# A change to a kernel

A Trainium2 kernel in Tile for eight cores. Each change is traced through the code before it is run; then its result is given, and at the end why.

## The inputs

From the reference program:

~~~python
D_MODEL = 1024
BATCH = 1
SEQ = 1024
DEPTH = 1
D_A = 512
D_B = 512
N_HEADS = 8
HEAD_DIM = 64
D_C = N_HEADS * HEAD_DIM
CONV_WIDTH = 31
CHUNK = 128
N_GROUPS_B = 4
GROUP_DIM_B = D_B // N_GROUPS_B
Q_BLOCK = 128
N_BRANCHES = 3
EPS = 1e-6
SPLIT_SIZES = (N_BRANCHES * D_MODEL, 2 * D_A, D_A, 2 * D_B, D_B, D_C, D_C, D_C, D_C, N_HEADS)
N_IN = N_BRANCHES * D_MODEL + 3 * D_A + 3 * D_B + 4 * D_C + N_HEADS
kernel_name = "hybrid_gated_conformer_gmlp_fox"
_first_inputs = setup_float32
_narrow_inputs = setup_float32
~~~

The reference program's inputs, by name, type and shape, before any split over the cores:

~~~text
x: bfloat16 [1, 1024, 1024]
norm_g: bfloat16 [1, 1024]
w_in: bfloat16 [1, 1024, 8200]
b_gate: bfloat16 [1, 3072]
conv_w: bfloat16 [1, 31, 512]
conv_b: bfloat16 [1, 512]
conv_norm_g: bfloat16 [1, 512]
conv_norm_b: bfloat16 [1, 512]
w_a: bfloat16 [1, 512, 1024]
gmlp_norm_g: bfloat16 [1, 512]
w_s: bfloat16 [1, 4, 128, 128]
b_s: bfloat16 [1, 4, 128]
w_b: bfloat16 [1, 512, 1024]
q_norm_g: bfloat16 [1, 64]
k_norm_g: bfloat16 [1, 64]
b_f: bfloat16 [1, 8]
w_c: bfloat16 [1, 512, 1024]
w_out: bfloat16 [1, 1024, 1024]
~~~

## The kernel

This version passes the check below.

~~~python
import numpy as np
import ml_dtypes
import concourse.bass as bass
import concourse.tile as tile
from concourse import mybir
from concourse.libnrt import (
    PhysicalAddress,
    get_dma_mask_from_physical,
    logical_to_physical_core_id,
)
BF = mybir.dt.bfloat16
F32 = mybir.dt.float32
I32 = mybir.dt.int32
ALU = mybir.AluOpType
ACTF = mybir.ActivationFunctionType
AX = mybir.AxisListType
EPS = 1e-6
NEG = -1e30
ALL = ("core_a", "core_b", "hbm")
GROUPS = [list(range(8))]
LNEXP = "natural_log_exp_and_others"
EXPTANH = "exp_and_others"
_W = dict(I4=32, J0=36, J1=36, J2=36, J3=36, D4=4, D12=4, MS=128, MT=128, TRI=128, BLK=128, IND=4, UP=64)
_OFF = {}
_o = 0
for _n, _w in _W.items():
    _OFF[_n] = _o
    _o += _w
C_END = _o
C_SPLIT = _OFF["MS"]
def input_shard_spec():
    return {
        "x": (None, ALL, None),
        "conv_w": (None, None, ALL),
        "conv_b": (None, ALL),
        "conv_norm_g": (None, ALL),
        "conv_norm_b": (None, ALL),
        "gmlp_norm_g": (None, ALL),
        "w_a": (None, None, ALL),
        "w_b": (None, None, ALL),
        "w_c": (None, None, ALL),
        "w_s": (None, ("core_a", "core_b"), None, None),
        "b_s": (None, ("core_a", "core_b"), None),
        "b_f": (None, ALL),
    }
def _constants():
    c = np.zeros((128, C_END), np.float32)
    p = np.arange(128)[:, None]
    f = np.arange(128)[None, :]
    def put(n, a):
        c[:, _OFF[n]:_OFF[n] + _W[n]] = a
    put("MS", np.where(f > p, NEG, 0.0))
    put("MT", np.where(f < p, NEG, 0.0))
    put("TRI", p <= f)
    put("BLK", (p // 64 == f // 64) / 64.0)
    put("I4", (p % 32) == np.arange(32)[None, :])
    sh = np.arange(36)[None, :] // 4
    po = np.arange(36)[None, :] % 4
    for pi in range(4):
        put("J%d" % pi, 0.5 * (p == 30 - 4 * sh + pi - po) * (p <= 30))
    put("IND", (p // 32) == np.arange(4)[None, :])
    put("D4", (p < 4) * (p == np.arange(4)[None, :]))
    put("D12", (p < 12) * (p // 3 == np.arange(4)[None, :]))
    a = np.arange(8)
    put("UP", np.broadcast_to((a[None, :] < a[:, None]).reshape(1, 64), (128, 64)))
    return c.astype(ml_dtypes.bfloat16)
class _InOrder:
    def __init__(self, tc, eng):
        self._tc, self._eng, self._last = tc, eng, None
    def chain(self, ins):
        if self._last is not None:
            self._tc.add_manual_dep(
                ins, self._last.name,
                mybir.DependencyInfo(mybir.DependencyClass.NoSync, mybir.DependencyReason.SCHED_ONLY),
                reason="engine order")
        self._last = ins
    def __getattr__(self, name):
        fn = getattr(self._eng, name)
        def call(*a, **k):
            r = fn(*a, **k)
            self.chain(r.ins)
            return r
        return call
def _sync(tc, later, earlier, why):
    tc.add_manual_dep(
        later.ins, earlier.ins.name,
        mybir.DependencyInfo(mybir.DependencyClass.Sync, mybir.DependencyReason.DATA),
        reason=why,
    )
def kernel(tc, ins, outs):
    with tc.sbuf_pool(name="sb", bufs=1) as sb, tc.psum_pool(name="pw", bufs=4) as pw, \
            tc.psum_pool(name="pn", bufs=4) as pn:
        _body(tc, ins, outs, sb, pw, pn)
def _body(tc, ins, outs, sb, pw, pn):
    nc = tc.nc
    V, S, G, T, SP = (_InOrder(tc, e) for e in (nc.vector, nc.scalar, nc.gpsimd, nc.tensor, nc.sync))
    out = outs[0]
    w_in = ins["w_in"][0]
    def st(name, shape, dt=BF):
        return sb.tile(shape, dt, name=name, tag=name)
    def psw():
        return pw.tile([128, 512], F32, name="psw", tag="psw")
    def psn():
        return pn.tile([128, 512], F32, name="psn", tag="psn")
    mm = T.matmul
    xs = st("xs", [128, 1024])
    S.dma_start(out=xs[:, 0:512], in_=ins["x"][0, :, 0:512])
    S.dma_start(out=xs[:, 512:1024], in_=ins["x"][0, :, 512:1024])
    pid = nc.sync.partition_id()
    idt = st("idt", [128, 128])
    V.memset(idt[:], 0.0)
    G.affine_select(out=idt[:], in_=idt[:], compare_op=ALU.not_equal, fill=1.0, base=0, pattern=[[-1, 128]], channel_multiplier=1)
    ident = idt[:]
    ngr = st("ngr", [8, 128])
    S.dma_start(out=ngr[:], in_=ins["norm_g"][0].rearrange("(k p) -> k p", p=128))
    S.preload_act_table_set(LNEXP)
    def wload(dst, off, n):
        return SP.dma_start(
            out=dst, in_=w_in[:, bass.ds(off + pid * n, n)].rearrange("(k p) c -> p k c", p=128))
    def sec(s):
        return 3072 + 512 * s
    U_, G_, ZA, UB, VB, ZB, Q_, K_, VV, CZ = range(10)
    w_qk = st("w_qk", [128, 8, 128])
    w_vv = st("w_vv", [128, 8, 129])
    w_ug = st("w_ug", [128, 8, 128])
    w_zz = st("w_zz", [128, 8, 128])
    w_uc = st("w_uc", [128, 8, 128])
    w_g = st("w_g", [128, 8, 3, 128])
    wload(w_ug[:, :, 0:64], sec(U_), 64)
    wload(w_ug[:, :, 64:128], sec(G_), 64)
    wfr = st("wfr", [128, 8])
    SP.dma_start(out=wfr[:], in_=w_in[bass.ds(pid * 128, 128), 8192:8200])
    wload(w_vv[:, :, 0:64], sec(VB), 64)
    wload(w_vv[:, :, 64:128], sec(VV), 64)
    cst = st("cst", [128, C_END])
    consts = nc.inline_tensor(_constants(), name="consts")
    def C(n, rows=slice(0, 128)):
        return cst[rows, _OFF[n]:_OFF[n] + _W[n]]
    par = st("par", [128, 12])
    for i, n in enumerate(("conv_b", "conv_norm_g", "conv_norm_b")):
        for g in range(2):
            SP.dma_start(out=par[:, 2 * i + g:2 * i + g + 1], in_=ins[n][0:1, 32 * g:32 * g + 32].to_broadcast([4, 32]))
    SP.dma_start(out=par[:, 6:7], in_=ins["gmlp_norm_g"][0:1, :].to_broadcast([2, 64]))
    SP.dma_start(out=par[0:64, 7:8], in_=ins["q_norm_g"][0].rearrange("(c u) -> c u", u=1))
    SP.dma_start(out=par[64:128, 7:8], in_=ins["k_norm_g"][0].rearrange("(c u) -> c u", u=1))
    SP.dma_start(out=par[:, 8:9], in_=ins["b_f"][0:1, :].to_broadcast([128, 1]))
    SP.dma_start(out=par[:, 9:12], in_=ins["b_gate"][0].rearrange("(g c p) -> g c p", g=3, p=128)[
        :, bass.ds(pid, 1), :].rearrange("g c p -> p (g c)"))
    hT = st("hT", [128, 8, 1024])
    wfT = st("wfT", [128, 8, 1])
    vall = st("vall", [128, 8, 8], F32)
    call = st("call", [128, 8, 16], F32)
    exA = [st("exA%d" % c, [128, 8, 256]) for c in range(2)]
    exB = [st("exB%d" % c, [128, 8, 256]) for c in range(2)]
    exC = [st("exC%d" % c, [128, 8, 256]) for c in range(2)]
    mr = [st("mr%d" % i, [128, 8, n]) for i, n in enumerate((64, 32, 32))]
    ev = [st("ev%d" % o, [128, 8, 256]) for o in range(4)]
    warm = st("warm", [128, 512])
    V.memset(warm[:], 0.0)
    ones = st("ones", [128, 128])
    V.memset(ones[:], 1.0)
    qx = st("qx", [128, 1024])
    kx = st("kx", [128, 1024])
    V.memset(qx[64:96, :], 0.0)
    V.memset(qx[64:76, :], 1.0)
    epsc = st("epsc", [128, 1], F32)
    V.memset(epsc[:], EPS)
    mhalf = st("mhalf", [128, 8], F32)
    V.memset(mhalf[:], -0.5)
    shared = [hT[:], wfT[:], vall[:], call[:], ] + [t[:] for t in exA + exB + exC + mr + ev]
    with tc.collective(replica_groups=GROUPS, shared_outs=shared, sems=23) as cc:
        sem = list(cc.sems)
        nsem = [0]
        def new_sem():
            nsem[0] += 1
            return sem[nsem[0] - 1]
        class Batch:
            def __init__(self):
                self.sem, self.inc, self.acq = new_sem(), 0, []
            def send(self, dst, src, acq, **kw):
                self.inc += cc.remote_dma_broadcast_einops(dst, src, remote_sem=self.sem, **kw)
                self.acq.append(acq)
                trig = cc.last_trigger
                G.chain(trig.ins)
                return trig
            def done(self):
                cc.wait_inc(self.sem, self.inc, acquire=self.acq)
        def send(dst, src, acq, **kw):
            b = Batch()
            trig = b.send(dst, src, acq, **kw)
            b.done()
            return trig
        wps = psn()
        def warmup(n, wps=wps):
            for _ in range(n):
                mm(wps[:], lhsT=warm[:, 0:128], rhs=warm[:], start=True, stop=True)
        warmup(5)
        ssa = st("ssa", [128, 3], F32)
        junk = st("junk", [128, 1024])
        V.tensor_tensor_reduce(out=junk[:, 0:512], in0=xs[:, 0:512], in1=xs[:, 0:512], scale=1.0 / 1024,
                               scalar=EPS, op0=ALU.mult, op1=ALU.add, accum_out=ssa[:, 1:2])
        S.activation(out=junk[:, 704:1024], in_=xs[:, 704:1024], func=ACTF.Square, accum_out=ssa[:, 0:1])
        V.tensor_tensor_reduce(out=junk[:, 512:704], in0=xs[:, 512:704], in1=xs[:, 512:704], scale=1.0 / 1024,
                               scalar=ssa[:, 1:2], op0=ALU.mult, op1=ALU.add, accum_out=ssa[:, 2:3])
        rl = st("rl", [128, 1], F32)
        rx = st("rx", [128, 1])
        ng = st("ng", [128, 8], F32)
        tps = [psw(), psw()]
        ngp = psn()
        for k in range(8):
            mm(tps[k // 4][:, (k % 4) * 128:(k % 4) * 128 + 128], lhsT=xs[:, k * 128:(k + 1) * 128], rhs=ident, start=True, stop=True)
            if k == 1:
                mm(ngp[:, 0:8], lhsT=ngr[:], rhs=idt[0:8, 0:8], start=True, stop=True)
        xT = st("xT", [128, 1024])
        V.tensor_copy(xT[:, 0:256], tps[0][:, 0:256])
        V.tensor_copy(ng[:], ngp[:, 0:8])
        S.activation(out=rl[:], in_=ssa[:, 0:1], func=ACTF.Ln, scale=1.0 / 1024, bias=ssa[:, 2:3])
        S.activation(out=rx[:], in_=rl[:], func=ACTF.Exp, scale=-0.5)
        S.activation(out=xT[:, 256:512], in_=tps[0][:, 256:512], func=ACTF.Copy)
        S.activation(out=xT[:, 512:1024], in_=tps[1][:], func=ACTF.Copy)
        S.preload_act_table_set(EXPTANH)
        hTl = st("hTl", [128, 8, 128])
        rxb = psn()
        mm(rxb[:, 0:128], lhsT=rx[:].to_broadcast([128, 128]), rhs=ident, start=True, stop=True)
        trig = []
        send(wfT[:], wfr[:].unsqueeze(2), wfT[:], rearrange="R p S t -> S p R t")
        S.activation(out=w_vv[:, :, 128:129], in_=wfT[:], func=ACTF.Copy)
        def scaled(k, lo, hi):
            V.scalar_tensor_tensor(out=hTl[:, k, lo:hi], in0=xT[:, k * 128 + lo:k * 128 + hi], scalar=ng[:, k:k + 1],
                                   in1=rxb[:, lo:hi], op0=ALU.mult, op1=ALU.mult)
        for h in range(2):
            scaled(0, 64 * h, 64 * h + 64)
            bt = Batch()
            at = hT[:, 0, :].rearrange("p (r h t) -> p h r t", r=8, h=2)[:, h]
            trig.append(bt.send(at, hTl[:, 0, 64 * h:64 * h + 64], at, repeat="R p t -> S p R t"))
            bt.done()
        for k in range(1, 8):
            scaled(k, 0, 128)
            if k != 7:
                bt = Batch()
            trig.append(bt.send(hT[:, k, :].rearrange("p (r t) -> p r t", r=8), hTl[:, k, :], hT[:, k, :],
                                repeat="R p t -> S p R t"))
            if k != 6:
                bt.done()
        warmup(2)
        d = SP.dma_start(out=cst[:, 0:C_SPLIT], in_=consts[:, 0:C_SPLIT])
        _sync(tc, d, trig[5], "behind the gather of h")
        cw = st("cw", [31, 64])
        SP.dma_start(out=cw[:], in_=ins["conv_w"][0])
        wsr = st("wsr", [128, 128])
        SP.dma_start(out=wsr[:], in_=ins["w_s"][0, 0])
        wload(w_qk[:, :, 0:64], sec(Q_), 64)
        wload(w_qk[:, :, 64:128], sec(K_), 64)
        SP.dma_start(out=cst[:, C_SPLIT:], in_=consts[:, C_SPLIT:])
        bsb = st("bsb", [128, 128])
        SP.dma_start(out=bsb[:], in_=ins["b_s"][0].to_broadcast([128, 128]))
        wload(w_uc[:, :, 0:64], sec(UB), 64)
        wload(w_uc[:, :, 64:128], sec(CZ), 64)
        wload(w_zz[:, :, 0:64], sec(ZA), 64)
        wload(w_zz[:, :, 64:128], sec(ZB), 64)
        wload(w_g[:, :, 0, :], 0, 128)
        u_ps, g_ps = psw(), psw()
        vv_ps = [psn(), psn(), psw()]
        def by_phase(p, w, k, hs=(None,)):
            for hf_ in hs:
                for g in range(2):
                    for ph in range(4):
                        o = p[32 * ph:32 * ph + 32, 256 * g:256 * g + 256]
                        i_ = hT[:, k, ph:1024:4]
                        if hf_ is not None:
                            o, i_ = (v.rearrange("p (r h q) -> p h r q", r=8, h=2)[:, hf_] for v in (o, i_))
                        mm(o, lhsT=w[:, k, 32 * g:32 * g + 32], rhs=i_,
                           start=(k == 0 and g == 0 and not hf_), stop=(k == 7 and g == 1))
        def by_half(p, w, k):
            for h in range(2):
                mm(p[64 * h:64 * h + 64, :], lhsT=w[:, k, :], rhs=hT[:, k, h * 512:(h + 1) * 512],
                   start=(k == 0), stop=(k == 7))
        def first_ug(ks):
            for k in ks:
                for hs in (((0,), (1,)) if k == 0 else ((None,),)):
                    by_phase(g_ps, w_ug[:, :, 64:128], k, hs)
                    by_phase(u_ps, w_ug[:, :, 0:64], k, hs)
        def first_vv(ks):
            for k in ks:
                for t in range(8):
                    mm(vv_ps[t // 3][:, (t % 3) * 129:(t % 3) * 129 + 129], lhsT=hT[:, k, t * 128:(t + 1) * 128],
                       rhs=w_vv[:, k, :], start=(k == 0 and t % 3 == 0), stop=(k == 7 and t in (2, 5, 7)))
        first_ug((0,))
        first_vv((0, 1))
        first_ug((1, 2))
        first_vv((2, 3))
        first_ug((3, 4))
        first_vv((4, 5, 6, 7))
        prm = psn()
        mm(prm[:, 128:256], lhsT=wsr[:], rhs=ident, start=True, stop=True)
        for pi in range(4):
            for g in range(2):
                mm(prm[32 * pi:32 * pi + 32, 36 * g:36 * g + 36], lhsT=cw[:, 32 * g:32 * g + 32],
                   rhs=C("J%d" % pi, slice(0, 31)), start=True, stop=True)
        cwt = st("cwt", [128, 72])
        V.tensor_copy(cwt[:], prm[:, 0:72])
        wsT = st("wsT", [128, 128])
        pf = st("pf", [128, 12], F32)
        V.tensor_copy(pf[:], par[:])
        hf = st("hf", [128, 12], F32)
        V.tensor_scalar(out=hf[:], in0=pf[:], scalar1=0.5, scalar2=None, op0=ALU.mult)
        hq = st("hq", [128, 1], F32)
        V.tensor_scalar(out=hq[:], in0=pf[:, 7:8], scalar1=0.125, scalar2=None, op0=ALU.mult)
        gng = pf[:, 6:7]
        d12 = st("d12", [12, 4], F32)
        G.tensor_copy(d12[:], C("D12", slice(0, 12)))
        dg = st("dg", [128, 72, 32])
        G.tensor_tensor(out=dg[:], in0=cwt[:].unsqueeze(2).to_broadcast([128, 72, 32]),
                        in1=C("I4").unsqueeze(1).to_broadcast([128, 72, 32]), op=ALU.mult)
        app = st("app", [128, 2, 264])
        G.memset(app[:, :, 0:8], 0.0)
        vx = st("vx", [128, 8, 65])
        G.memset(vx[:, :, 64:65], 1.0)
        G.memset(kx[64:96, :], 0.0)
        G.memset(kx[96:100, :], 1.0)
        msw = st("msw", [128, 512])
        G.memset(msw[:, 0:512], 0.0)
        G.tensor_copy(msw[:, 384:512], C("MS"))
        first_ug((5, 6, 7))
        vb = st("vb", [128, 8, 64])
        vsq = st("vsq", [128, 8, 64], F32)
        fx = st("fx", [128, 8], F32)
        pvs = []
        for b in range(3):
            n = 3 if b < 2 else 2
            pvs.append((vv_ps[b][:, 0:n * 129].rearrange("p (t c) -> p t c", c=129), slice(3 * b, 3 * b + n)))
        for pv, tt in pvs:
            V.tensor_scalar(out=fx[:, tt], in0=pv[:, :, 128], scalar1=pf[:, 8:9], scalar2=None, op0=ALU.add)
        fa = st("fa", [128, 8], F32)
        fe = st("fe", [128, 8], F32)
        fl = st("fl", [128, 8], F32)
        V.scalar_tensor_tensor(out=fa[:], in0=fx[:], scalar=-1.0, in1=fx[:], op0=ALU.mult, op1=ALU.max)
        tg = st("tg", [128, 2, 256])
        S.activation(out=tg[:], in_=g_ps[:].rearrange("p (g q) -> p g q", g=2), func=ACTF.Tanh, scale=0.5)
        V.scalar_tensor_tensor(out=app[:, :, 8:264], in0=tg[:], scalar=1.0, in1=u_ps[:].rearrange("p (g q) -> p g q", g=2),
                               op0=ALU.add, op1=ALU.mult)
        S.preload_act_table_set(LNEXP)
        S.activation(out=fe[:], in_=fa[:], func=ACTF.Exp, scale=-1.0)
        S.activation(out=fl[:], in_=fe[:], func=ACTF.Ln, bias=1.0)
        for pv, tt in pvs:
            V.tensor_copy(vb[:, tt, :], pv[:, :, 0:64])
        for pv, tt in pvs:
            S.activation(out=vsq[:, tt, :], in_=pv[:, :, 0:64], func=ACTF.Square)
        l2 = st("l2", [128, 2, 8], F32)
        lr = st("lr", [128, 2, 8], F32)
        l3 = st("l3", [128, 3, 2, 8])
        lfm = st("lfm", [128, 8, 8], F32)
        V.scalar_tensor_tensor(out=l2[:, 0, :], in0=fx[:], scalar=0.0, in1=fl[:], op0=ALU.min, op1=ALU.subtract)
        V.tensor_tensor(out=lfm[:], in0=l2[:, 0, :].unsqueeze(1).to_broadcast([128, 8, 8]),
                        in1=C("UP").rearrange("p (j i) -> p j i", i=8), op=ALU.mult)
        V.tensor_reduce(out=l2[:, 1, :], in_=lfm[:], axis=AX.X, op=ALU.add)
        V.tensor_copy(l3[:, 0], l2[:])
        V.tensor_tensor(out=lr[:], in0=l2[:], in1=l3[:, 0], op=ALU.subtract)
        V.tensor_copy(l3[:, 1], lr[:])
        V.tensor_tensor(out=l3[:, 2], in0=lr[:], in1=l3[:, 1], op=ALU.subtract)
        V.tensor_tensor(out=wsT[:], in0=prm[:, 128:256], in1=C("TRI"), op=ALU.mult)
        vst = st("vst", [128, 8], F32)
        V.tensor_reduce(out=vst[:], in_=vsq[:], axis=AX.X, op=ALU.add)
        tv = send(vall[:], vst[:], vall[:], repeat="R p f -> S p R f")
        for pv, tt in pvs:
            S.activation(out=vx[:, tt, 0:64], in_=pv[:, :, 64:128], func=ACTF.Copy)
        qk_ps = [psw(), psw()]
        for h in range(2):
            for k in range(8):
                mm(qk_ps[h][:], lhsT=w_qk[:, k, :], rhs=hT[:, k, h * 512:(h + 1) * 512], start=(k == 0), stop=(k == 7))
        sqk = st("sqk", [128, 1024])
        rqk = st("rqk", [128, 1024], F32)
        for h in range(2):
            S.activation(out=sqk[:, h * 512:(h + 1) * 512], in_=qk_ps[h][:], func=ACTF.Square)
        cps2 = psn()
        def conv(ss):
            for i in ss:
                g, s = divmod(i, 9)
                mm(cps2[:, 256 * g:256 * g + 256], lhsT=dg[:, 36 * g + 4 * s:36 * g + 4 * s + 4, :].rearrange("p j c -> p (j c)"),
                   rhs=app[:, g, 8 - s:264 - s], start=(s == 0), stop=(s == 8))
        conv(range(0, 6))
        cps = psn()
        for i in range(3):
            mm(cps[:, 0:8], lhsT=C("TRI"), rhs=l3[:, i, 0, :], start=(i == 0), stop=False)
        for i in range(3):
            mm(cps[:, 0:8], lhsT=ones[:], rhs=l3[:, i, 1, :], start=False, stop=(i == 2))
        ssp = [psn(), psn()]
        conv(range(6, 9))
        mm(ssp[0][:], lhsT=C("BLK"), rhs=sqk[:, 0:512], start=True, stop=True)
        conv(range(9, 12))
        mm(ssp[1][:], lhsT=C("BLK"), rhs=sqk[:, 512:1024], start=True, stop=True)
        for h in range(2):
            S.activation(out=rqk[:, h * 512:(h + 1) * 512], in_=ssp[h][:], func=ACTF.Ln, bias=epsc[:])
            S.activation(out=rqk[:, h * 512:(h + 1) * 512], in_=rqk[:, h * 512:(h + 1) * 512], func=ACTF.Exp, scale=-0.5)
        cd = st("cd", [128, 8, 3])
        c2 = st("c2", [128, 8], F32)
        V.tensor_scalar(out=cd[:, :, 0], in0=cps[:, 0:8], scalar1=-1.0, scalar2=None, op0=ALU.mult)
        V.scalar_tensor_tensor(out=c2[:], in0=cps[:, 0:8], scalar=-1.0, in1=cd[:, :, 0], op0=ALU.mult, op1=ALU.subtract)
        V.tensor_copy(cd[:, :, 1], c2[:])
        V.tensor_tensor(out=cd[:, :, 2], in0=c2[:], in1=cd[:, :, 1], op=ALU.subtract)
        cdp = [cps[0:12, 128 + 128 * h:256 + 128 * h] for h in range(2)]
        for h in range(2):
            mm(cdp[h], lhsT=cd[:, 4 * h:4 * h + 4, :].rearrange("p j s -> p (j s)"), rhs=ident, start=True, stop=True)
        conv(range(12, 18))
        V.tensor_tensor(out=kx[64:76, 0:512].rearrange("p (j q) -> p j q", j=4),
                        in0=cdp[0].unsqueeze(1).to_broadcast([12, 4, 128]),
                        in1=C("D12", slice(0, 12)).unsqueeze(2).to_broadcast([12, 4, 128]), op=ALU.mult)
        for h in range(2):
            r = slice(h * 512, (h + 1) * 512)
            V.scalar_tensor_tensor(out=qx[0:64, r], in0=qk_ps[h][0:64, :], scalar=hq[0:64, 0:1],
                                   in1=rqk[0:64, r], op0=ALU.mult, op1=ALU.mult)
            V.scalar_tensor_tensor(out=kx[0:64, r], in0=qk_ps[h][64:128, :], scalar=pf[64:128, 7:8],
                                   in1=rqk[64:128, r], op0=ALU.mult, op1=ALU.mult)
        csb = st("csb", [128, 2, 256])
        csq = st("csq", [128, 2, 256])
        for g in range(2):
            S.activation(out=csb[:, g, :], in_=cps2[:, 256 * g:256 * g + 256], func=ACTF.Identity, bias=pf[:, g:g + 1])
        for j in range(4):
            S.activation(out=kx[64:76, 512 + j * 128:512 + (j + 1) * 128], in_=cdp[1], func=ACTF.Copy,
                         scale=d12[:, j:j + 1])
        S.preload_act_table_set(EXPTANH)
        rv = st("rv", [128, 8], F32)
        rvi = st("rvi", [128, 8], F32)
        vh = st("vh", [128, 4, 2, 64])
        def tree8(E, name, src, n):
            t4 = st(name + "4", [128, 4, n], F32)
            t2 = st(name + "2", [128, 2, n], F32)
            t1 = st(name + "1", [128, n], F32)
            E.tensor_tensor(out=t4[:], in0=src[:, 0:4, :], in1=src[:, 4:8, :], op=ALU.add)
            E.tensor_tensor(out=t2[:], in0=t4[:, 0:2, :], in1=t4[:, 2:4, :], op=ALU.add)
            E.tensor_tensor(out=t1[:], in0=t2[:, 0, :], in1=t2[:, 1, :], op=ALU.add)
            return t1
        rvs = tree8(G, "rvs", vall, 8)
        G.tensor_scalar(out=rv[:], in0=rvs[:], scalar1=1.0 / 512, scalar2=EPS, op0=ALU.mult, op1=ALU.add)
        G.tensor_tensor(out=rvi[:], in0=rv[:], in1=mhalf[:], op=ALU.pow)
        for h in range(2):
            G.tensor_tensor(out=vh[:, :, h, :], in0=vb[:, 4 * h:4 * h + 4, :],
                            in1=rvi[:, 4 * h:4 * h + 4].unsqueeze(2).to_broadcast([128, 4, 64]), op=ALU.mult)
        V.tensor_tensor(out=csq[:], in0=csb[:], in1=csb[:], op=ALU.mult)
        cz_ps, ub_ps = psw(), psw()
        for k in range(8):
            by_half(cz_ps, w_uc[:, :, 64:128], k)
        for k in range(8):
            by_half(ub_ps, w_uc[:, :, 0:64], k)
        stp = psn()
        for m in range(2):
            for i, src in enumerate((csb, csq)):
                for g in range(2):
                    mm(stp[:, 8 * m + 4 * i:8 * m + 4 * i + 4], lhsT=src[:, g, m * 128:(m + 1) * 128], rhs=C("IND"),
                       start=(g == 0), stop=(g == 1))
        cstat = st("cstat", [128, 16], F32)
        V.tensor_copy(cstat[:], stp[:, 0:16])
        ts = send(call[:], cstat[:], call[:], repeat="R p f -> S p R f")
        d = wload(w_g[:, :, 1, :], 1024, 128)
        _sync(tc, d, tv, "behind the gmlp statistics")
        wload(w_g[:, :, 2, :], 2048, 128)
        w_abc = [st("w_%s" % n, [128, 4, 128]) for n in "abc"]
        for i, (n, wt) in enumerate(zip("bac", (w_abc[1], w_abc[0], w_abc[2]))):
            src = ins["w_" + n][0].rearrange("(r q j) c -> q r j c", q=4, j=16)
            for q in range(4):
                SP.dma_start(out=wt[:, q, :], in_=src[q])
        wo = st("wo", [128, 8, 1024])
        for k in range(8):
            SP.dma_start(out=wo[:, k, :], in_=ins["w_out"][0, k * 128:(k + 1) * 128, :])
        xr = [st("xr%d" % i, [128, 512 if i == 0 else 256]) for i in range(3)]
        for i, (p0, n) in enumerate(((0, 64), (64, 32), (96, 32))):
            nb = 128 // n
            for b in range(nb):
                w = 1024 // nb
                SP.dma_start(out=xr[i][n * b:n * b + n, :], in_=ins["x"][0, p0:p0 + n, b * w:b * w + w])
        ubs = st("ubs", [128, 512])
        tcz = st("tcz", [128, 512])
        czs = st("czs", [128, 512])
        scz = st("scz", [128, 512])
        S.activation(out=tcz[:], in_=cz_ps[:], func=ACTF.Tanh, scale=0.5)
        S.activation(out=czs[:], in_=cz_ps[:], func=ACTF.Copy)
        S.activation(out=ubs[:], in_=ub_ps[:], func=ACTF.Copy)
        nm = st("nm", [128, 8])
        nm1 = st("nm1", [128, 4], F32)
        junk2 = st("junk2", [128, 512])
        def scores(i):
            w = 128 * (i + 1)
            for lo in range(0, w, 512):
                n = min(512, w - lo)
                p = psn()
                mm(p[:, 0:n], lhsT=qx[0:76, i * 128:(i + 1) * 128], rhs=kx[0:76, lo:lo + n], start=True, stop=True)
                if lo + n < w:
                    V.tensor_reduce(out=nm1[:, i - 4:i - 3], in_=p[:, 0:n], axis=AX.X, op=ALU.max, negate=True)
                else:
                    V.tensor_tensor_reduce(out=junk2[:, 0:n], in0=p[:, 0:n], in1=msw[:, 512 - n:512], scale=-1.0,
                                           scalar=nm1[:, i - 4:i - 3] if lo else 3e38, op0=ALU.add, op1=ALU.min,
                                           accum_out=nm[:, i:i + 1])
        def maxrow(h):
            p = psn()
            mm(p[0:4, 0:128], lhsT=nm[:, 4 * h:4 * h + 4], rhs=ident, start=True, stop=True)
            V.tensor_tensor(out=qx[96:100, h * 512:(h + 1) * 512].rearrange("p (j q) -> p j q", j=4),
                            in0=p[0:4, 0:128].unsqueeze(1).to_broadcast([4, 4, 128]),
                            in1=C("D4", slice(0, 4)).unsqueeze(2).to_broadcast([4, 4, 128]), op=ALU.mult)
        qxv = qx[0:100, :].rearrange("p (r c t) -> p r c t", r=8, c=2)
        packs = ((0,), (1, 7), (2, 6), (3, 5), (4,))
        poff = {}
        off = 0
        for j in (0, 1, 2, 6, 3, 4, 5, 7):
            off += 64 * (j % 2)
            poff[j] = off
            off += (8 - j) * 64
        pt = [st("pt%d" % c, [128, off]) for c in range(2)]
        for c in range(2):
            for j in (1, 3, 5, 7):
                G.memset(pt[c][:, poff[j] - 64:poff[j]], 0.0)
        def probs(c, fill=()):
            for n_, pk in enumerate(packs):
                for f in fill[n_:n_ + 1]:
                    f()
                p = psn()
                o = 0
                for j in pk:
                    n = (8 - j) * 64
                    mm(p[:, o:o + n].rearrange("p (r t) -> p r t", t=64), lhsT=kx[0:100, j * 128:(j + 1) * 128],
                       rhs=qxv[:, j:8, c, :], start=True, stop=False)
                    mm(p[:, o:o + 64], lhsT=ident, rhs=cst[:, _OFF["MT"] + 64 * c:_OFF["MT"] + 64 * c + 64], start=False, stop=True)
                    o += n
                if pk[0] % 2:
                    o = 0
                    for j in pk:
                        n = (8 - j) * 64
                        S.activation(out=pt[c][:, poff[j]:poff[j] + n], in_=p[:, o:o + n], func=ACTF.Exp)
                        o += n
                else:
                    S.activation(out=pt[c][:, poff[pk[0]]:poff[pk[0]] + o], in_=p[:, 0:o], func=ACTF.Exp)
        rden = [st("rden%d" % c, [128, 4], F32) for c in range(2)]
        on = [st("on%d" % c, [128, 2, 2, 64]) for c in range(2)]
        oc = [st("oc%d" % c, [128, 4, 64]) for c in range(2)]
        def attend(c):
            po = psn()
            pov = po[:, 0:260].rearrange("p (i d) -> p i d", d=65)
            for i in range(4):
                for j in range(2 * i + 2):
                    o = poff[j] + (2 * i - j) * 64
                    mm(pov[:, i, :], lhsT=pt[c][:, o:o + 128], rhs=vx[:, j, :],
                       start=(i == 0 and j == 0), stop=(i == 3 and j == 7))
            V.reciprocal(out=rden[c][:], in_=pov[:, :, 64])
            V.tensor_tensor(out=on[c][:].rearrange("p i h d -> p h i d"), in0=pov[:, :, 0:64].rearrange("p (h i) d -> p h i d", h=2),
                            in1=rden[c][:].rearrange("p (h i) -> p h i", h=2).unsqueeze(3).to_broadcast([128, 2, 2, 64]), op=ALU.mult)
        def attend_out(c):
            p = psn()
            for i in range(2):
                mm(p[:, i * 128:i * 128 + 128], lhsT=on[c][:, i, :, :].rearrange("p h d -> p (h d)"), rhs=ident, start=True, stop=True)
            V.tensor_tensor(out=oc[c][:], in0=p[:, 0:256].rearrange("p (r t) -> p r t", r=4),
                            in1=scz[:].rearrange("p (r c t) -> p r c t", r=4, c=2)[:, :, c, :], op=ALU.mult)
        wide = [st("wide%d" % i, [128, 8, 32]) for i in range(3)]
        def ln_cols():
            ct = tree8(G, "ct", call, 16)
            ctv = ct[:].rearrange("p (m s h) -> p m s h", m=2, s=2)
            t8 = [st("ln%d" % i, [128, 8], F32) for i in range(3)]
            tv_ = [t[:].rearrange("p (m h) -> p m h", h=4) for t in t8]
            rt = float(np.sqrt(512.0))
            G.tensor_tensor(out=tv_[0], in0=ctv[:, :, 0, :], in1=ctv[:, :, 0, :], op=ALU.mult)
            G.tensor_scalar(out=t8[0][:], in0=t8[0][:], scalar1=-1.0 / 512, scalar2=None, op0=ALU.mult)
            G.tensor_tensor(out=tv_[1], in0=ctv[:, :, 1, :], in1=tv_[0], op=ALU.add)
            G.tensor_scalar(out=t8[1][:], in0=t8[1][:], scalar1=0.0, scalar2=512 * EPS, op0=ALU.max, op1=ALU.add)
            G.tensor_tensor(out=t8[2][:], in0=t8[1][:], in1=mhalf[:], op=ALU.pow)
            G.tensor_scalar(out=wide[0][:], in0=t8[2][:].unsqueeze(2).to_broadcast([128, 8, 32]), scalar1=rt, scalar2=None, op0=ALU.mult)
            rb = wide[0][:, :, 0].rearrange("p (m h) -> p m h", h=4)
            G.tensor_tensor(out=tv_[0], in0=ctv[:, :, 0, :], in1=rb, op=ALU.mult)
            G.tensor_scalar(out=t8[0][:], in0=t8[0][:], scalar1=-1.0 / 512, scalar2=None, op0=ALU.mult)
            G.tensor_copy(wide[1][:], t8[0][:].unsqueeze(2).to_broadcast([128, 8, 32]))
            G.tensor_tensor(out=wide[2][:], in0=t8[0][:].unsqueeze(2).to_broadcast([128, 8, 32]), in1=wide[1][:], op=ALU.subtract)
        def ln_bcast():
            wv = [w[:].rearrange("p (m h) c -> p m (h c)", h=4) for w in wide]
            rsb, nbb = psn(), psn()
            for m in range(2):
                o = slice(m * 128, (m + 1) * 128)
                mm(rsb[:, o], lhsT=wv[0][:, m, :], rhs=ident, start=True, stop=True)
            for m in range(2):
                o = slice(m * 128, (m + 1) * 128)
                mm(nbb[:, o], lhsT=wv[1][:, m, :], rhs=ident, start=True, stop=False)
                mm(nbb[:, o], lhsT=wv[2][:, m, :], rhs=ident, start=False, stop=True)
            return rsb, nbb
        def ln_apply(rsb, nbb):
            t1 = st("t1", [128, 2, 256], F32)
            t2 = st("t2", [128, 2, 256])
            ty = st("ty", [128, 2, 256])
            yy = st("yy", [128, 2, 256])
            V.tensor_tensor(out=t1[:], in0=csb[:], in1=rsb[:, 0:256].unsqueeze(1).to_broadcast([128, 2, 256]), op=ALU.mult)
            V.tensor_tensor(out=t2[:], in0=t1[:], in1=nbb[:, 0:256].unsqueeze(1).to_broadcast([128, 2, 256]), op=ALU.add)
            V.scalar_tensor_tensor(out=sza[:], in0=tza[:], scalar=1.0, in1=za_ps[:], op0=ALU.add, op1=ALU.mult)
            for g in range(2):
                S.activation(out=ty[:, g, :], in_=t2[:, g, :], func=ACTF.Tanh, scale=hf[:, 2 + g:3 + g], bias=hf[:, 4 + g:5 + g])
                V.tensor_scalar(out=yy[:, g, :], in0=t2[:, g, :], scalar1=hf[:, 2 + g:3 + g], scalar2=hf[:, 4 + g:5 + g], op0=ALU.mult, op1=ALU.add)
            V.tensor_tensor(out=yy[:], in0=yy[:], in1=sza[:].rearrange("p (g q) -> p g q", g=2), op=ALU.mult)
            for c in range(2):
                tv_, yv_ = (t[:].rearrange("p g (r c t) -> p g r c t", r=8, c=2)[:, :, :, c, :] for t in (ty, yy))
                for g in range(2):
                    V.scalar_tensor_tensor(out=aac[c][:, g, :].rearrange("p (r t) -> p r t", r=8), in0=tv_[:, g], scalar=1.0,
                                           in1=yv_[:, g], op0=ALU.add, op1=ALU.mult)
        def spread(dst, src, batch):
            return batch.send(dst[:], src, dst[:], repeat="R (i j) m -> S (R j) i m", sizes={"j": 16})
        tgate = st("tgate", [128, 3, 2, 512])
        hv = hT[:].rearrange("p k (r c t) -> p k r c t", r=8, c=2)
        class Gate:
            def __init__(self, g, c):
                self.g, self.c, self.k, self.p = g, c, 0, psw()
            def step(self, n):
                for k in range(self.k, self.k + n):
                    mm(self.p[:].rearrange("p (r t) -> p r t", r=8), lhsT=w_g[:, k, self.g, :], rhs=hv[:, k, :, self.c, :],
                       start=(k == 0), stop=(k == 7))
                self.k += n
            def act(self):
                S.activation(out=tgate[:, self.g, self.c, :], in_=self.p[:], func=ACTF.Tanh, scale=0.5,
                             bias=hf[:, 9 + self.g:10 + self.g])
        def gate(g, c):
            x_ = Gate(g, c)
            x_.step(8)
            x_.act()
        za_ps, zb_ps = psw(), psw()
        tza = st("tza", [128, 512])
        tzb = st("tzb", [128, 512])
        sza = st("sza", [128, 512])
        szb = st("szb", [128, 512])
        ubz = st("ubz", [128, 512])
        def idle():
            pass
        ln_cols()
        aac = [st("aa%d" % c, [128, 2, 128]) for c in range(2)]
        bbc = [st("bb%d" % c, [128, 4, 64]) for c in range(2)]
        for i in range(4):
            scores(i)
        g00 = Gate(0, 0)
        g00.step(4)
        scores(4)
        g00.step(4)
        scores(5)
        g00.act()
        g10 = Gate(1, 0)
        g10.step(4)
        scores(6)
        g10.step(4)
        maxrow(0)
        scores(7)
        g10.act()
        for k in range(8):
            by_phase(za_ps, w_zz[:, :, 0:64], k)
        S.activation(out=tza[:], in_=za_ps[:], func=ACTF.Tanh, scale=0.5)
        rsb, nbb = ln_bcast()
        maxrow(1)
        g20 = Gate(2, 0)
        g20.step(4)
        g01 = Gate(0, 1)
        def z_gates():
            ln_apply(rsb, nbb)
            for k in range(8):
                by_half(zb_ps, w_zz[:, :, 64:128], k)
            S.activation(out=tzb[:], in_=zb_ps[:], func=ACTF.Tanh, scale=0.5)
        def mix():
            mxp = psn()
            for n in range(4):
                mm(mxp[:, n * 128:(n + 1) * 128], lhsT=vh[:, n, :, :].rearrange("p h c -> p (h c)"), rhs=wsT[:], start=True, stop=True)
            mxs = st("mxs", [128, 512], F32)
            V.scalar_tensor_tensor(out=mxs[:].rearrange("p (n t) -> p n t", n=4), in0=mxp[:].rearrange("p (n t) -> p n t", n=4),
                                   scalar=gng, in1=bsb[:].unsqueeze(1).to_broadcast([128, 4, 128]), op0=ALU.mult, op1=ALU.add)
            V.scalar_tensor_tensor(out=szb[:], in0=tzb[:], scalar=1.0, in1=zb_ps[:], op0=ALU.add, op1=ALU.mult)
            V.tensor_tensor(out=ubz[:], in0=ubs[:], in1=szb[:], op=ALU.mult)
            for c in range(2):
                V.tensor_tensor(out=bbc[c][:], in0=mxs[:].rearrange("p (r c t) -> p r c t", r=4, c=2)[:, :, c, :],
                                in1=ubz[:].rearrange("p (r c t) -> p r c t", r=4, c=2)[:, :, c, :], op=ALU.mult)
            V.scalar_tensor_tensor(out=scz[:], in0=tcz[:], scalar=1.0, in1=czs[:], op0=ALU.add, op1=ALU.mult)
        probs(0, (idle, idle, z_gates, idle, idle))
        mix()
        g20.step(4)
        g20.act()
        attend(0)
        bt, bt1 = Batch(), Batch()
        spread(exA[0], aac[0][:].rearrange("p g q -> p (g q)"), bt)
        spread(exA[1], aac[1][:].rearrange("p g q -> p (g q)"), bt1)
        spread(exB[0], bbc[0][:].rearrange("p r t -> p (r t)"), bt)
        bt.done()
        probs(1, (idle, idle, lambda: g01.step(4), idle, lambda: attend_out(0)))
        bt = Batch()
        spread(exC[0], oc[0][:].rearrange("p r t -> p (r t)"), bt)
        bt.done()
        g01.step(4)
        g01.act()
        bt = bt1
        spread(exB[1], bbc[1][:].rearrange("p r t -> p (r t)"), bt)
        attend(1)
        g11 = Gate(1, 1)
        g11.step(3)
        attend_out(1)
        spread(exC[1], oc[1][:].rearrange("p r t -> p (r t)"), bt)
        bt.done()
        pieces = ((0, 0, 64), (1, 0, 32), (1, 32, 32))
        vA = [e[:].rearrange("p (f b) (g r t) -> p f b g r t", f=4, b=2, g=2, r=8) for e in exA]
        vB = [e[:].rearrange("p (h q) (r t) -> p h q r t", h=2, r=4) for e in exB]
        vC = [e[:].rearrange("p (h q) (r t) -> p h q r t", h=2, r=4) for e in exC]
        gv = tgate[:].rearrange("p g c (r t) -> p g c r t", r=8)
        mb = [[st("mb%d_%d" % (i, g), [128, 8, pc_[2]]) for g in range(3)] for i, pc_ in enumerate(pieces)]
        mab = [st("mab%d" % i, [128, 8, pc_[2]]) for i, pc_ in enumerate(pieces)]
        mg = [st("mg%d" % i, [128, 8, pc_[2]]) for i, pc_ in enumerate(pieces)]
        def gated(i, g, y):
            c, t0, tn = pieces[i]
            V.scalar_tensor_tensor(out=mb[i][g][:], in0=gv[:, g, c, :, t0:t0 + tn], scalar=1.0,
                                   in1=y[:, 0:8 * tn].rearrange("p (r t) -> p r t", r=8), op0=ALU.add, op1=ALU.mult)
        def y_ab(i):
            c, t0, tn = pieces[i]
            yb = psw()
            ybv = yb[:, 0:8 * tn].rearrange("p (h r t) -> p h r t", h=2, r=4)
            for q in range(4):
                mm(ybv, lhsT=w_abc[1][:, q, :], rhs=vB[c][:, :, q, :, t0:t0 + tn], start=(q == 0), stop=(q == 3))
            ya = psw()
            yav = ya[:, 0:8 * tn].rearrange("p (r t f) -> p f r t", r=8, f=4)
            for q in range(4):
                g, b = divmod(q, 2)
                mm(yav, lhsT=w_abc[0][:, q, :], rhs=vA[c][:, :, b, g, :, t0 // 4:(t0 + tn) // 4], start=(q == 0), stop=(q == 3))
            gated(i, 1, yb)
            gated(i, 0, ya)
            V.tensor_tensor(out=mab[i][:], in0=mb[i][0][:], in1=mb[i][1][:], op=ALU.add)
        mrt = {}
        def y_c(i):
            c, t0, tn = pieces[i]
            yc = psw()
            for q in range(4):
                mm(yc[:, 0:8 * tn].rearrange("p (h r t) -> p h r t", h=2, r=4), lhsT=w_abc[2][:, q, :],
                   rhs=vC[c][:, :, q, :, t0:t0 + tn], start=(q == 0), stop=(q == 3))
            gated(i, 2, yc)
            V.tensor_tensor(out=mg[i][:], in0=mab[i][:], in1=mb[i][2][:], op=ALU.add)
            mrt[i] = send(mr[i][:], mg[i][:], mr[i][:], rearrange="R p S t -> S p R t")
        ops = {}
        def project_out(i, o, lo, n, k0=0, k1=8):
            tn = pieces[i][2]
            nb = 128 // tn
            if k0 == 0:
                ops[o] = psn()
            op = ops[o]
            for k in range(k0, k1):
                for b in range(nb):
                    at = b * (1024 // nb) + lo
                    mm(op[tn * b:tn * b + tn, 0:n], lhsT=mr[i][:, k, :], rhs=wo[:, k, at:at + n], start=(k == 0), stop=(k == 7))
            if k1 == 8:
                V.scalar_tensor_tensor(out=ev[o][:, 0, :], in0=op[:, 0:n], scalar=0.25, in1=xr[i][:, lo:lo + n],
                                       op0=ALU.mult, op1=ALU.add)
        parts = (slice(1, 8),)
        def deliver(os_):
            sms = [[new_sem() for h in parts] for o in os_]
            for arm in tc.SwitchCoreId([mybir.EngineType.Pool], n=128):
                r = arm.logical % 8
                base = arm.logical - r
                root = logical_to_physical_core_id(base)
                dst = PhysicalAddress.from_phys(root)
                mask = get_dma_mask_from_physical(arm.pa.phys, root)
                for o, sm in zip(os_, sms):
                    if r == 0:
                        for h, q_ in enumerate(parts):
                            tot = sum(bin(get_dma_mask_from_physical(logical_to_physical_core_id(base + q), root)).count("1")
                                      for q in range(q_.start, q_.stop))
                            cc.wait_inc(sm[h], tot, acquire=[ev[o][:, q_, :]])
                    else:
                        cc.remote_dma(ev[o][:, r, :], ev[o][:, 0, :], remote_sem=sm[0], pid=dst.pnc,
                                      routing_id=dst.rid, dma_engine_mask=mask)
        def store(i, o, lo, n):
            c, t0, tn = pieces[i]
            nb = 128 // tn
            rows = out[0].rearrange("(r p) f -> p r f", p=128)[64 * c + t0:64 * c + t0 + tn]
            for rs in ((slice(0, 4), slice(4, 8)) if False and i == 0 else (slice(0, 8),)):
                for b in range(nb):
                    at = b * (1024 // nb) + lo
                    d = SP.dma_start(out=rows[:, rs, at:at + n], in_=ev[o][tn * b:tn * b + tn, rs, :])
                    if o == 1 and b == 0:
                        _sync(tc, d, mrt[2], "behind the last exchange")
        y_ab(0)
        y_c(0)
        g11.step(5)
        g11.act()
        y_ab(1)
        project_out(0, 0, 0, 256)
        deliver((0,))
        project_out(0, 1, 256, 256, 0, 6)
        g21 = Gate(2, 1)
        g21.step(4)
        g21.step(4)
        g21.act()
        y_c(1)
        y_ab(2)
        y_c(2)
        project_out(0, 1, 256, 256, 6)
        deliver((1,))
        project_out(1, 2, 0, 256)
        project_out(2, 3, 0, 256)
        deliver((2, 3))
        with tc.If(pid == 0):
            if True:
                store(0, 0, 0, 256)
                store(0, 1, 256, 256)
                store(1, 2, 0, 256)
                store(2, 3, 0, 256)
~~~

## The check

Each version is built for the chip and then run in the instruction-level simulator with its race detector on. The run must end, and the outputs must be finite and agree with the reference within bounds. A version can fail by a data race, a semaphore race, a deadlock, NaN or inf, wrong values, a read of memory that it has not written, or a refusal by the build. The simulator fills memory that was never written with NaN and refuses most reads of bytes that still belong to an earlier tile. Tile gives a tile its slot at its first write; tiles of one tag take their slots in the order in which the code first writes them, while other ready work may be reordered; a deadlock over slots is found when the kernel is built.

## Change 1, to the kernel above

~~~diff
--- before.py
+++ after.py
@@ -168,7 +168,7 @@
     mhalf = st("mhalf", [128, 8], F32)
     V.memset(mhalf[:], -0.5)
     shared = [hT[:], wfT[:], vall[:], call[:], ] + [t[:] for t in exA + exB + exC + mr + ev]
-    with tc.collective(replica_groups=GROUPS, shared_outs=shared, sems=23) as cc:
+    with tc.collective(replica_groups=GROUPS, shared_outs=shared, sems=25) as cc:
         sem = list(cc.sems)
         nsem = [0]
         def new_sem():
@@ -715,7 +715,7 @@
             gated(i, 1, yb)
             gated(i, 0, ya)
             V.tensor_tensor(out=mab[i][:], in0=mb[i][0][:], in1=mb[i][1][:], op=ALU.add)
-        mrt = {}
+        mrt, lsm = {}, {}
         def y_c(i):
             c, t0, tn = pieces[i]
             yc = psw()
@@ -724,7 +724,10 @@
                    rhs=vC[c][:, :, q, :, t0:t0 + tn], start=(q == 0), stop=(q == 3))
             gated(i, 2, yc)
             V.tensor_tensor(out=mg[i][:], in0=mab[i][:], in1=mb[i][2][:], op=ALU.add)
-            mrt[i] = send(mr[i][:], mg[i][:], mr[i][:], rearrange="R p S t -> S p R t")
+            kw = {}
+            if i:
+                lsm[i] = kw["local_sem"] = new_sem()
+            mrt[i] = send(mr[i][:], mg[i][:], mr[i][:], rearrange="R p S t -> S p R t", **kw)
         ops = {}
         def project_out(i, o, lo, n, k0=0, k1=8):
             tn = pieces[i][2]
@@ -774,7 +777,8 @@
         y_ab(1)
         project_out(0, 0, 0, 256)
         deliver((0,))
-        project_out(0, 1, 256, 256, 0, 6)
+        project_out(0, 1, 256, 256)
+        deliver((1,))
         g21 = Gate(2, 1)
         g21.step(4)
         g21.step(4)
@@ -782,8 +786,6 @@
         y_c(1)
         y_ab(2)
         y_c(2)
-        project_out(0, 1, 256, 256, 6)
-        deliver((1,))
         project_out(1, 2, 0, 256)
         project_out(2, 3, 0, 256)
         deliver((2, 3))
~~~

### Trace

1. Hunks in order.
   - `sems=23` becomes 25.
   - A dict `lsm` is made beside `mrt`.
   - `y_c` gives `send` a `local_sem` from `new_sem()` for i = 1 and 2. It touches two semaphores and the reads of `mg[1]`, `mg[2]`.
   - `project_out(0, 1, 256, 256)` now runs k = 0..7 in one call, followed at once by `deliver((1,))`. It touches one `psn` slot, `ev[1]` and one semaphore.
   - The late `project_out(..., 6)` and the late `deliver((1,))` go.

2. Do the semaphores suffice? Before the change:
   - wfT takes 1, the two halves of k=0 take 2, and k=1..6 take 6 (k=7 shares the batch of k=6), making 9.
   - `vall` and `call` make 11, `bt, bt1` make 13, and exC[0] makes 14. exC[1] uses bt1.
   - The three mr sends make 17.
   - `deliver` takes 1+1+2, making 21.

   With two local ones the count is 23, so the last index is 22 of 25. Against 256 per core the growth is small. No index runs out, and two stay spare as before.

3. Do all cores number them alike? `y_c` and `deliver` call `new_sem()` at trace time, outside the arms (`sms = [[new_sem() ...` precedes `SwitchCoreId`). The new order is mr0, ev0, ev1, mr1, local1 and so on. In `y_c`, `kw["local_sem"] = new_sem()` runs before `send` builds its `Batch`, so local1 precedes mr1's remote semaphore. Each has its own index, the same on every core. No increment from the ev1 delivery can meet the wait for mr1.

4. Does `**kw` reach the call? `send(dst, src, acq, **kw)` passes it to `b.send`, which passes it to `remote_dma_broadcast_einops(..., remote_sem=self.sem, **kw)`. `self.inc +=` needs a number. That callee's signature and its return value under `local_sem` are not printed, and the Trainium skill does not say. The keyword itself is forwarded intact.

5. Who waits for the local semaphore? `lsm[1]` and `lsm[2]` are stored and never read. Such a wait could protect the source bytes, so the question is whether `mg[1]` or `mg[2]` is overwritten. Each is `st("mg%d" ...)` with its own tag in a pool of bufs=1. Its only writer is the `V.tensor_tensor(out=mg[i][:]` before the send, called once per i. Nothing overwrites the source, so no data race follows. The wait on arrivals is still `cc.wait_inc(self.sem, self.inc, ...)` on the remote semaphore.

6. Can the unwaited local increment race with a clear when the collective closes? No printed line clears these semaphores or waits for them, and the closing code is left out. This stays a possible C, not shown by the printed lines.

7. PSUM for the moved projection. `ops[1] = psn()` is created at k0=0. Formerly it stayed open across `y_c(1)`, `y_ab(2)`, `y_c(2)`. Now it is filled and read by the `scalar_tensor_tensor` in the same call. With 4 bufs in `pn`, holding time shrinks. The matmuls for b = 0 and 1 write partitions 0..63 and 64..127, each with start at k=0 and stop at k=7. The column groups cover separate quadrants, so one start does not clear the other's bits. N=256 fp32 is 1 KiB, inside the bank.

8. Are the inputs ready earlier? k=6 and 7 read `mr[0][:, 6:8, :]`. The wait of `send(mr[0])` acquires the whole `mr[0][:]`, and `y_c(0)` precedes. `wo[:, k, 256:512]` was loaded by SP much earlier as a tracked tile. `xr[0][:, 256:512]` exists, as xr[0] is 512 wide. `ev[1][:, 0, :]` has its only local writer here.

9. Is there a deadlock in the earlier delivery? On the root, Pool waits for seven ev[1] arrivals before it triggers mr1. The senders r=1..7 need `ev[1][:, 0]`, which comes from mr[0] only. The root's share of mr[0] was triggered in `y_c(0)`, ahead of both deliveries. No sender needs the root's mr1 to send ev[1]. Then the root triggers mr1, and the others' mr1 waits end. No cycle: the chain is mr0, ev0, ev1, mr1, mr2, ev2/3.

10. Remote writes to `ev[1][:, r, :]` on the root go to slices r=1..7, and the local V write goes to slice 0, so they are disjoint. The root's `wait_inc` acquires slice 1:8, and `store` reads later. Nothing earlier touches ev[1] on the root.

11. The store: `o == 1 and b == 0` still uses `mrt[2]`, set by `y_c(2)` before the `tc.If`. It only delays the store. Gate(2,1) takes one `psw` slot and is read before `y_c(1)`, as before.

12. Weighing. Moving the delivery forward shortens lifetimes and adds no cycle. The riskiest new item is the local semaphore that nobody waits for. Its source bytes are closed by the unique tags of `mg[i]`, while its handling at the close of the collective is unprinted. The forecast is a pass, with a semaphore race as the main rival.

Verdict before the run: it passes the check (chance of passing: 62 in 100).

### Result

The version failed with a semaphore race.

~~~text
concourse.bass_interp.WorkerRaceCondition: Worker process crashed during simulation: 2 (exit code 1), 3 (exit code 1), 4 (exit code 1), 5 (exit code 1), 6 (exit code 1), 7 (exit code 1), 8 (exit code 1)
Worker 2 raised bass_rust.SemaphoreRace: Pool (I-3976) clears semaphore 118:collective_17_88 from 16 to 0 but is not ordered after these increments of it, which may then land after it:
Pool (I-1470) (incremented it to 16)
(The other workers' errors are in this exception's `raised`, and on stderr.)
~~~

## Trying a fix

Steps 5 and 6 name the fault: nobody waits on `lsm[1]` or `lsm[2]`. Semaphore 118 is likely one of them on worker 2: Pool I-1470 raises it to 16, and nothing orders that before I-3976's clear. Each local count of 16 needs an announced wait.

~~~diff
--- before.py
+++ after.py
@@ -729,4 +729,6 @@
                 lsm[i] = kw["local_sem"] = new_sem()
             mrt[i] = send(mr[i][:], mg[i][:], mr[i][:], rearrange="R p S t -> S p R t", **kw)
+            if i:
+                cc.wait_inc(lsm[i], 16, acquire_for_writing=[mg[i][:]])
         ops = {}
         def project_out(i, o, lo, n, k0=0, k1=8):
~~~

Both local counts become announced, so the kernel's end waits for 16 on each before the semaphores are cleared. No engine is held and no semaphore is added, so no deadlock is expected. The main risk is the count: 16 is read from one message, and the other send is assumed to match because its form is the same. A smaller risk is that a local source tile is refused under `acquire_for_writing=`. The moved delivery closes no cycle. Chance of passing: 85 in 100.

The patched version passed the check.

The pass confirms that announcing 16 on both `lsm[1]` and `lsm[2]` is enough, with the default `cc.wait_inc` and without a later write of `mg[i]`. The patch cures the fault, keeps every line of the change and gives up no overlap that the code shows. The line was tested for i = 1 and 2 together, not apart, and the patched version was not run on a chip. No other printed send passes a `local_sem`.

## Why change 1 failed

The rule is that a count which a semaphore gains must be ordered before the clear that follows it. It comes from the message and from how Tile ends a kernel, not from a skill page: at the end of the kernel every announced count is waited for, and one that was never announced is not. Before the change no send was given a `local_sem`, and `done()` announced each batch's remote count. The change gave the sends of `mr[1]` and `mr[2]` a local count each that no line announced.

No run on a chip is shown. In the simulator the reported value was already 16 when cleared, but the message says that nothing orders the increment before the clear, so it may land after it. The data of `mg[1]` and `mg[2]` is not at risk, since no later line writes either tile.

The trace in hindsight. Step 6 asked the right question, whether the unwaited increment can race with a clear, and dropped it as "not shown by the printed lines". It treated the absence of a visible clear as an absence of evidence. The printed code does not show the clear, but it showed the odd one out. Every other semaphore that gains a count is passed to `cc.wait_inc`, through `done()` or in `deliver`. Step 5 found that no line reads `lsm[1]` and `lsm[2]`, but asked only about overwriting `mg[i]`, which is the data half of the question. Step 12 kept the race only as a rival. The patched version passes with no new write of `mg[i]`, so the missing announcement was the whole fault.

Step 9 is also wrong in its premise: "Pool waits for seven ev[1] arrivals before it triggers mr1". By default `cc.wait_inc` executes nothing and holds no engine, so on the root the `cc.wait_inc` in `deliver` holds up no send. Its conclusion of no cycle stands. Step 3 lists the new order as "mr0, ev0, ev1, mr1, local1", which is false and contradicts its own later sentence: `new_sem()` for the local semaphore runs before `send`, so the order is mr0, ev0, ev1, local1, mr1. Its conclusion that every core numbers them alike stands. The semaphore count in step 2 recounts correctly: 21 before, 23 after, with two spare.

To carry over. When a change makes a semaphore gain a count, as a new `local_sem` does, check that the count is ordered before the semaphore's clear that follows it, for instance by a `cc.wait_inc` that announces it, even if the source buffer is never rewritten.
